# A change to a kernel

A Trainium2 kernel in Tile. Each change is traced through the code before it is run; then its result is given, and at the end why.

## The inputs

From the reference program:

~~~python
D_MODEL = 1024
BATCH = 1
SEQ = 256
DEPTH = 1
HG_HEADS = 4
HG_HEAD_K = 128
HG_HEAD_V = 128
HG_KEY = HG_HEADS * HG_HEAD_K
HG_VAL = HG_HEADS * HG_HEAD_V
GLA_HEADS = 4
GLA_HEAD_K = 64
GLA_HEAD_V = 128
GLA_KEY = GLA_HEADS * GLA_HEAD_K
GLA_VAL = GLA_HEADS * GLA_HEAD_V
GLA_GATE_RANK = 16
GLA_GATE_NORMALIZER = 16.0
MIX_WIDTH = HG_VAL + GLA_VAL
IN_SPLITS = (HG_KEY, HG_KEY, HG_VAL, HG_VAL, GLA_KEY, GLA_KEY, GLA_VAL, GLA_GATE_RANK, GLA_VAL)
IN_WIDTH = sum(IN_SPLITS)
CHUNK = 64
PEER_HEADS = 8
PEER_N_KEYS = 128
PEER_N_EXPERTS = PEER_N_KEYS * PEER_N_KEYS
PEER_QUERY_DIM = 256
PEER_HALF = PEER_QUERY_DIM // 2
PEER_TOPK = 16
PEER_BLOCK = 128
EPS = 1e-6
N_BRANCH = 4
BRANCH_W = D_MODEL // 2
DN_HEADS = 4
DN_DK = BRANCH_W // DN_HEADS
DN_DV = BRANCH_W // DN_HEADS
DN_CHUNK = 64
CONV_W = 4
GM_GROUPS = 4
GM_CH = BRANCH_W // GM_GROUPS
GM_CHUNK = 128
SW_HEADS = 8
SW_KV_HEADS = 2
SW_HD = BRANCH_W // SW_HEADS
SW_WINDOW = 128
SW_BLOCK = 128
MEM_LEN = 256
def setup_inputs(seed=0):
    out = dict(first_inputs(seed))
    for name, value in second_inputs(seed + 1).items():
        if name != "x":
            out[name + "_2"] = value
    return out
def setup_inputs(seed=0):
    import zlib
    import numpy as np
    out = dict(_drawn_inputs(seed))
    spreads = {}
    factors = {'hg_lower_logits': 4.292,
     'hg_norm_g': 3.03,
     'gla_norm_g': 2.877,
     'norm_mem_2': 6.334,
     'sinks_2': 120.897,
     'dn_norm_2': 4.532,
     'gm_norm_2': 8.0,
     'spatial_b_2': 5.462,
     'norm2_g': 2.878}
    for name, (base, spread) in spreads.items():
        noise = np.random.default_rng([zlib.crc32(name.encode()), seed]).standard_normal(out[name].shape)
        drawn = base * np.exp(spread * noise) if base else spread * noise
        out[name] = __import__('jax').numpy.asarray(drawn.astype(out[name].dtype))
    for name, factor in factors.items():
        out[name] = (out[name] * factor).astype(out[name].dtype)
    return out
~~~

## The kernel

This version passes the check below. Parts that the changes do not touch are left out, as marked.

~~~python
from contextlib import ExitStack
import numpy as np
import concourse.bass as bass
import concourse.tile as tile
from concourse import mybir
from concourse._compat import with_exitstack
F32 = mybir.dt.float32
F32R = mybir.dt.float32r
BF = mybir.dt.bfloat16
I32 = mybir.dt.int32
U32 = mybir.dt.uint32
AF = mybir.ActivationFunctionType
OP = mybir.AluOpType
AX = mybir.AxisListType
PSUM = bass.MemoryType.PSUM
P = 128
T = 256
NB = T // P
D = 1024
KC = D // P
EPS = 1e-6
NEG = -1.0e30
AHEAD, LAG = (3, 4), (2, 3)
N_SLOT, N_PAIR = 28, 6
N_EARLY, N_LATE = 8, 4
SLOT_US = 2.7
ZW = 7.0
SHARE, AH, LAST = 2, 2, 4
SC_OF = (0, 1, 2, 3, 4, 6, 5, 7)
LEVELS = (1, 2, 4, 8, 16, 32, 64)
C_N1, C_NP, C_NM, C_BG, C_HG, C_CW, C_SB = 0, 8, 16, 24, 26, 34, 82
C_END = 86
R_HN, R_GN, R_DN, R_AL, R_DT, R_SK = 0, 128, 256, 384, 388, 392
R_END = R_GM = 400
M_ID, M_TRI, M_LOW, M_UP = 0, 1, 2, 3
(G_IN, G_V, G_G, G_OUT, G_Q, G_OUT2, G_MEM, G_QKV, G_SWQ, G_XMQ, Z_GU, Z_GV, G_AGAIN, Z_GZ, Z_SW, Z_XM, Z_DN, G_GATE,
 G_O2, G_END) = (0, 3, 5, 7, 9, 12, 15, 17, 20, 21, 22, 23, 24, 29, 30, 31, 32, 33, 45, 47)
AGAIN = G_AGAIN - G_QKV
STREAM = (*range(12), 7, 8, *range(12, 22), *range(15, 20), *range(22, 40))
SPLIT = ((G_IN, G_Q), (Z_GU, G_AGAIN), (Z_GZ, G_END))
UP_B, UP_C, UP_M, UP_A = 0, 1, 2, 3
def run(*gens):
    live = list(gens)
    while live:
        for g in list(live):
            try:
                next(g)
            except StopIteration:
                live.remove(g)
def weave(main, fill, rate):
    due, more, i = 0.0, True, 0
    for waits in main:
        if waits is True:
            next(fill)
            yield
            continue
        due += rate(i) if callable(rate) else rate
        i += 1
        while more and due >= 1.0:
            due -= 1.0
            try:
                next(fill)
# ... lines 63 to 68 left out
    def go(f):
        try:
            r = next(f)
            wake[f] = now + (gap if r is None else step if r is True else r)
        except StopIteration:
            del wake[f]
# ... lines 75 to 84 left out
def until(d, *keys):
    for _ in range(10000):
        if all(k in d for k in keys):
            return
        yield True
    raise KeyError(keys)
def chain(*gens):
    for g in gens:
        yield from g
@with_exitstack
def kernel_body(ctx, tc, I, out, dbg=None):
    nc = tc.nc
    dbg = dbg or {}
    V, S, G, TE = nc.vector, nc.scalar, nc.gpsimd, nc.tensor
    cpool = ctx.enter_context(tc.tile_pool(name="consts", bufs=1))
    big = ctx.enter_context(tc.tile_pool(name="big", bufs=N_SLOT))
    pairs = ctx.enter_context(tc.tile_pool(name="pairs", bufs=N_PAIR))
    work = ctx.enter_context(tc.tile_pool(name="work", bufs=2))
    psum = ctx.enter_context(tc.tile_pool(name="psum", bufs=3, space=PSUM))
    first, late = ctx.enter_context(ExitStack()), {}
    early = first.enter_context(tc.tile_pool(name="early", bufs=N_EARLY))
    ctx.enter_context(tc.manual_schedule())
    def slot(name, dt=F32):
        return big.tile([P, 1024], dt, tag="slot", name=name)
    def slot3(name, n, w=P, dt=F32):
        return slot(name, dt)[:, :n * w].rearrange("p (a b) -> p a b", b=w)
    def early3(name, n, w=P, dt=F32):
        t = early.tile([P, 1024], dt, tag="early", name=name)
        return t[:, :n * w].rearrange("p (a b) -> p a b", b=w)
    turn = {"at": 0, "ring": N_PAIR}
    def pair(name, dt=F32):
        k = turn["at"] % turn["ring"]
        turn["at"] += 1
        return (pairs if k < N_PAIR else late["pairs"]).tile([P, 2048], dt, tag="pair", name=name)
    def more_pairs():
        first.close()
        late["pairs"] = ctx.enter_context(tc.tile_pool(name="late", bufs=N_LATE))
        turn.update(at=N_PAIR, ring=N_PAIR + N_LATE)
    def dump(name, ap, view):
        if name in dbg:
            nc.sync.dma_start(out=view(dbg[name]), in_=ap)
    raw, parts = {}, {}
    state = {"next": 0, "cut": 0, "depth": 8, "ahead": N_PAIR - 2, "share": 2}
    def is_split(i):
        return any(4 * a <= i < 4 * b for a, b in SPLIT)
    def chunks(t):
        return t.rearrange("p (c n) -> p c n", c=2)
    def load_to(n, queue=nc.sync):
        while state["next"] < min(n, 4 * G_END):
            i = state["next"]
            raw[i] = slot(f"w{i}")
            queue.dma_start(out=raw[i], in_=I["wts"][4 * STREAM[i // 4] + i % 4])
            state["next"] += 1
    def cut(x, hi, lo, eng=None):
        S.copy(hi, x)
        (eng or V).tensor_tensor(out=lo, in0=x, in1=hi.bitcast(F32), op=OP.subtract)
    def cut_to(n, eng=None):
        for i in range(state["cut"], min(n, state["next"])):
            if is_split(i):
                if i // 4 in (Z_GV, G_O2 + 1):
                    hi, lo = slot(f"wh{i}", F32R), slot(f"wl{i}", F32R)
                else:
                    wp = pair(f"wp{i}", F32R)
                    hi, lo = wp[:, :1024], wp[:, 1024:]
                cut(raw[i], hi, lo, eng or (G if state["pool"] and i % state["share"] == 0 else V))
                parts[i] = chunks(hi), chunks(lo)
        state["cut"] = max(state["cut"], min(n, state["next"]))
    def wt(g, c):
        i = 4 * g + c // 2
        load_to(i + 1 + state["depth"])
        cut_to(i + 1 + state["ahead"])
        return chunks(raw[i])[:, c % 2]
    def wt2(g, c):
        wt(g, c)
        return [p[:, c % 2] for p in parts[4 * g + c // 2]]
    xv = I["x"].rearrange("o (b p) d -> p (o b) d", p=P)
    xr = [slot(f"x{b}") for b in range(NB)]
    mats = cpool.tile([P, 4, P], F32, name="mats")
    ident, tri, low, up = [mats[:, i] for i in range(4)]
    chan = cpool.tile([P, C_END], F32, name="chan")
    lvl = cpool.tile([P, 7, P], F32, name="lvl")
    w_low = slot("w_low")
    w_glow, w_gup = w_low[:, :KC * 16].rearrange("p (c n) -> p c n", c=KC), w_low[:16, 512:768]
    rows = cpool.tile([P, R_END], F32, name="rows")
# ... lines 169 to 179 left out
    def row(i, name, queue=S):
        t = slot(name)
        queue.dma_start(out=t, in_=I["gains"][i:i + 1].to_broadcast([P, D]))
        return t
    one = cpool.tile([P, 1], F32, name="one")
    V.memset(one, 1.0)
    warm = cpool.tile([P, 1], F32, name="warm")
    S.activation(warm, one, AF.Exp)
    mhalf = cpool.tile([P, 1], F32, name="mhalf")
    V.memset(mhalf, -0.5)
    iota16 = cpool.tile([P, 16], BF, name="iota16")
    G.iota(iota16, pattern=[[1, 16]], base=0, channel_multiplier=0, allow_small_or_imprecise_dtypes=True)
    def bank(name, tag="pj"):
        return psum.tile([P, 512], F32, tag=tag, name=name)
    def bank4(name, tag="ps"):
        return bank(name, tag).rearrange("p (a b) -> p a b", b=P)
    def small(name, *shape, dt=F32, bufs=2):
        return work.tile([P, *shape], dt, tag=name, name=name, bufs=bufs)
    def rstd(ss, n, scale, name, eps=EPS):
# ... lines 199 to 211 left out
        return r
    state.update(pool=True, pe=0.0)
    def pe(us):
        state["pe"] += us
    def row_rstd(x, width, name, junk=None):
        ss = small("ss", 1)
        j = slot(f"{name}_sq") if junk is None else junk
        S.activation(j[:, :width], x, AF.Square, accum_out=ss)
        return rstd(ss, 1, 1.0 / width, name)
    def rstd2(ss):
        t = small("rst2", 2)
        V.tensor_scalar(t[:, 0:1], ss[:, 0:1], ss[:, 1:2], EPS, op0=OP.add, op1=OP.add)
        G.tensor_tensor(out=t[:, 1:2], in0=t[:, 0:1], in1=mhalf, op=OP.pow)
        return t[:, 1:2]
    def halves_rstd(x, junk, adds, meanwhile=lambda: None):
        ss = small("ssh", 2)
        for nh in range(2):
            s = slice(nh * 512, (nh + 1) * 512)
            adds[nh](s)
            S.activation(junk[:, s], x[:, s], AF.Square, scale=D ** -0.5, accum_out=ss[:, nh:nh + 1])
        r = rstd2(ss)
        meanwhile()
        return r
    def transposed(x, put, n=KC, scale=None):
        for h in range(n // 4):
            pt = bank4("pt")
            for c in range(4):
                cc = 4 * h + c
                if scale is None:
                    TE.transpose(pt[:, c], x[:, cc * P:(cc + 1) * P], ident)
                else:
                    TE.matmul(pt[:, c], x[:, cc * P:(cc + 1) * P], scale, start=True, stop=True)
            pe(1.1)
            yield
            put(h, pt)
        yield
    def put_into(dst):
        def put(h, pt):
            o = dst[:, 4 * h:4 * h + 4]
            if h % 2:
                V.tensor_copy(o, pt)
            else:
                S.copy(o, pt)
        return put
    def gained(o, pt, gain, h):
        V.tensor_tensor(out=o, in0=pt, in1=gain[:, 4 * h:4 * h + 4, None].to_broadcast([P, 4, P]), op=OP.mult)
    def mm3(ps, first, second, start, stop):
        (fh, fl), (sh, sl) = first, second
        TE.matmul(ps, fh, sh, start=start, stop=False)
        TE.matmul(ps, fh, sl, start=False, stop=False)
        TE.matmul(ps, fl, sh, start=False, stop=stop)
    def proj_tok(g, xT, name, n=KC, c0=0, w0=0):
        ps = bank(name)
        for c in range(n):
            x = xT(c0 + c)
            if isinstance(x, tuple):
                mm3(ps, x, wt2(g, w0 + c), c == 0, c == n - 1)
            else:
                TE.matmul(ps, x, wt(g, w0 + c), start=c == 0, stop=c == n - 1)
                pe(0.9)
            if c % 2:
                yield
        return ps
    def proj_chan(ps, g, cb, xT):
        s = slice(cb * P, (cb + 1) * P)
        for c in range(KC):
            x = xT(c)
            if isinstance(x, tuple):
                mm3(ps, [w[:, s] for w in wt2(g, c)], x, c == 0, c == KC - 1)
            else:
                TE.matmul(ps, wt(g, c)[:, s], x, start=c == 0, stop=c == KC - 1)
                pe(0.244)
    def scaled(x, name):
        xs = slot(f"{name}_s")
        r = row_rstd(x, D, name, xs)
        V.tensor_scalar(xs, x, r, None, op0=OP.mult)
        return xs
# ... lines 289 to 293 left out
        def put(h, pt):
            t = xT[b][:, 4 * h:4 * h + 4]
            if b == 0:
                gained(t, pt, chan[:, C_N1:C_N1 + 8], h)
            else:
                for c in range(4):
                    S.activation(t[:, c], pt[:, c], AF.Copy, scale=chan[:, C_N1 + 4 * h + c:C_N1 + 4 * h + c + 1])
            cut(t, xh[h][:, :, tb], xl[h][:, :, tb])
        xs = scaled(xr[b], f"n1{b}")
        yield
        yield from transposed(xs, put)
    def xT_all(c):
        return xh[c // 4][:, c % 4], xl[c // 4][:, c % 4]
    def xT_of(b):
        def f(c):
            return tuple(t[c // 4][:, c % 4, b * P:(b + 1) * P] for t in (xh, xl))
        return f
    lb = cpool.tile([P, 8, 4], F32, name="lb")
    l0, l1 = chan[:, C_HG:C_HG + 4], chan[:, C_HG + 4:C_HG + 8]
    fb, fa, nfb = lb[:, 5], lb[:, 6], lb[:, 7]
    gls_ = slot3("gls", 2 * KC, 16, F32R)
    gls = gls_[:, :KC], gls_[:, KC:]
    def bounds():
        V.tensor_tensor(out=lb[:, 0], in0=l0, in1=l1, op=OP.max)
        V.tensor_tensor(out=lb[:, 1], in0=l0, in1=lb[:, 0], op=OP.subtract)
        V.tensor_tensor(out=lb[:, 2], in0=l1, in1=lb[:, 0], op=OP.subtract)
        S.activation(lb[:, 1:3], lb[:, 1:3], AF.Exp)
        V.tensor_tensor(out=lb[:, 3], in0=lb[:, 1], in1=lb[:, 2], op=OP.add)
        V.reciprocal(lb[:, 4], lb[:, 3])
        V.tensor_tensor(out=fb, in0=lb[:, 2], in1=lb[:, 4], op=OP.mult)
        V.tensor_scalar(fb, fb, 0.5, None, op0=OP.mult)
        V.tensor_tensor(out=fa, in0=lb[:, 1], in1=lb[:, 4], op=OP.mult)
        V.tensor_tensor(out=fa, in0=fa, in1=fb, op=OP.add)
        V.tensor_scalar(nfb, fb, -1.0, None, op0=OP.mult)
        cut(w_glow, gls[0], gls[1])
    q1 = [early3(f"q1{b}", 6) for b in range(NB)]
    k1 = [early3(f"k1{b}", 6) for b in range(NB)]
    f1 = [early3(f"f1{b}", 6) for b in range(NB)]
    v1 = [slot3(f"v1{b}", 8) for b in range(NB)]
    og = [slot3(f"og{b}", 8) for b in range(NB)]
    def chan_pair(g, hh, name):
        ps = bank(name)
        for j in range(2):
            proj_chan(ps[:, j * T:(j + 1) * T], g, 2 * hh + j, xT_all)
        return ps
    def by_block(ap, b):
        return ap.rearrange("p (j b t) -> p j b t", j=2, b=NB)[:, :, b]
    def front_chan():
        two = psum.tile([P, 2, 512], F32, tag="acc", bufs=1, name="hf")
        pss = [bank("hf"), bank("hf"), two[:, 0], two[:, 1]]
        for c in range(KC):
            for cb in range(4):
                mm3(pss[cb][:, :T], [w[:, cb * P:(cb + 1) * P] for w in wt2(G_IN, c)], xT_all(c), c == 0, c == KC - 1)
        for h in range(4):
            th = small("th", 512)[:, :T]
            S.activation(th, pss[h][:, :T], AF.Tanh, scale=0.5)
            for b in range(NB):
                t = th[:, b * P:(b + 1) * P]
                V.tensor_scalar(f1[b][:, h], t, fb[:, h:h + 1], fa[:, h:h + 1], op0=OP.mult, op1=OP.add)
                V.tensor_scalar(k1[b][:, h], t, nfb[:, h:h + 1], fb[:, h:h + 1], op0=OP.mult, op1=OP.add)
        yield
        state["ahead"] = N_PAIR - 2
        ps = bank("glow")
        for c in range(KC):
            mm3(ps[:16, :T], [w[:, c] for w in gls], xT_all(c), c == 0, c == KC - 1)
        glow = slot("glow")[:16, :T]
        V.tensor_copy(glow, ps[:16, :T])
        for hh in range(2):
            ps = chan_pair(G_IN + 1, hh, "hq")
            th = small("th", 512)
            S.activation(th, ps, AF.Tanh, scale=0.5)
            ph = slot("ph")[:, :512]
            S.activation(ph, ps, AF.Copy, scale=0.5)
            for b in range(NB):
                V.scalar_tensor_tensor(q1[b][:, 2 * hh:2 * hh + 2], by_block(th, b), 1.0, by_block(ph, b),
                                       op0=OP.add, op1=OP.mult)
            if hh == 0:
                pz = bank("gz")
                for j in range(2):
                    TE.matmul(pz[:, j * T:(j + 1) * T], w_gup[:, j * P:(j + 1) * P], glow, start=True, stop=True)
                za, zm = small("th", 512), slot("zm")[:, :512]
                for j in range(2):
                    bg = chan[:, C_BG + j:C_BG + j + 1]
                    s = slice(j * T, (j + 1) * T)
                    S.activation(za[:, s], pz[:, s], AF.Abs, bias=bg)
                    V.tensor_scalar(zm[:, s], pz[:, s], bg, 0.0, op0=OP.add, op1=OP.min)
                S.activation(za, za, AF.Exp, scale=-1.0)
                S.activation(za, za, AF.Ln, bias=one)
                V.tensor_tensor(out=zm, in0=zm, in1=za, op=OP.subtract)
                for b in range(NB):
                    S.activation(f1[b][:, 4:6], by_block(zm, b), AF.Exp, scale=1.0 / 16.0)
            yield
        ps = chan_pair(G_IN + 2, 0, "gq")
        for b in range(NB):
            S.activation(q1[b][:, 4:6], by_block(ps, b), AF.Copy, scale=64.0 ** -0.5)
        yield
        ps = chan_pair(G_IN + 2, 1, "gk")
        for b in range(NB):
            S.copy(k1[b][:, 4:6], by_block(ps, b))
        yield
    def gate_tok(dst, ps, gain):
        th = small("th", 512)
        S.activation(th, ps, AF.Tanh, scale=0.5)
        V.scalar_tensor_tensor(th, th, 1.0, ps, op0=OP.add, op1=OP.mult)
        V.tensor_tensor(out=dst, in0=th.rearrange("p (h d) -> p h d", h=4),
                        in1=gain[:, None, :].to_broadcast([P, 4, P]), op=OP.mult)
    def front_both(g, put):
        ps = [bank("vg") for _ in range(NB)]
        for c in range(KC):
            w = wt2(g, c)
            for b in range(NB):
                mm3(ps[b], xT_of(b)(c), w, c == 0, c == KC - 1)
            yield
        for b in range(NB):
            put(b, ps[b])
        yield
    def front_v(half):
        def put(b, ps):
            S.copy(v1[b][:, 4 * half:4 * half + 4], ps.rearrange("p (h d) -> p h d", h=4))
        yield from front_both(G_V + half, put)
    def front_gate(b):
        for half in range(2):
            ps = yield from proj_tok(G_G + half, (lambda c: xT[b][:, c]) if b else xT_of(b), "g")
            gate_tok(og[b][:, 4 * half:4 * half + 4], ps, rows[:, (R_HN, R_GN)[half]:(R_HN, R_GN)[half] + P])
            yield
    s1 = slot3("s1", 8)
    G.memset(s1[:, 4:8], 0.0)
    def head_rows(h):
        return (h, 0, P) if h < 4 else (4 + (h - 4) // 2, 64 * (h % 2), 64 * (h % 2) + 64)
    def halves(t, m):
        v = t.rearrange("p a (n two m) -> p a n two m", two=2, m=m)
        return v[:, :, :, 0], v[:, :, :, 1]
    mx = {}
    def mixer_levels(b, lag):
        q, k, pfx = q1[b], k1[b], f1[b]
        new = early3 if b else slot3
        sc, sfx, ql, kl = new("sc", 8), new("sfx", 6), new("ql", 6), early3("kl", 6)
        fill = G if b == 0 else V
        fill.memset(sfx, 1.0)
        fill.memset(ql, 0.0)
        fill.memset(kl, 0.0)
        todo = []
        def scores(level, kt, qt):
            m = LEVELS[level - 1] if level else 0
            for i0, hs in ((0, (0, 1, 2, 3)), (4, (4, 6)), (6, (5, 7))):
                ps = bank4("lv")
                n = len(hs)
                ps, o = ps[:, :n], sc[:, i0:i0 + n]
                if m:
                    ps = ps[:, :, :P // 2].rearrange("p a (n m) -> p a n m", m=m)
                    o = halves(o, m)[1]
                    mask = halves(lvl[:, level - 1:level], m)[1].to_broadcast([P, n, P // (2 * m), m])
                else:
                    mask = mats[:, M_ID:M_ID + 1].to_broadcast([P, n, P])
                for j, h in enumerate(hs):
                    t, p0, p1 = head_rows(h)
                    q_ = halves(qt[p0:p1, t:t + 1], m)[1][:, 0] if m else qt[p0:p1, t]
                    TE.matmul(ps[:, j], kt[p0:p1, t], q_, start=True, stop=True)
                todo.append((level, o, mask, ps))
            pe(1.6)
        def place():
            for level, o, m, ps in todo:
                if level:
                    V.copy_predicated(o, m.bitcast(I32), ps)
                else:
                    V.tensor_tensor(out=o, in0=ps, in1=m, op=OP.mult)
            todo.clear()
        scores(0, k, q)
        yield
        for m in LEVELS:
            sh = [P, 6, P // (2 * m), m]
            (p0, p1), (s0, _) = halves(pfx, m), halves(sfx, m)
            V.tensor_tensor(out=halves(ql, m)[1], in0=halves(q, m)[1], in1=p1, op=OP.mult)
            if m > 1:
                V.tensor_tensor(out=halves(kl, m)[0], in0=halves(k, m)[0], in1=s0, op=OP.mult)
            place()
            V.tensor_tensor(out=s0, in0=s0, in1=p1[:, :, :, m - 1:m].to_broadcast(sh), op=OP.mult)
            V.tensor_tensor(out=p1, in0=p1, in1=p0[:, :, :, m - 1:m].to_broadcast(sh), op=OP.mult)
            for _ in range(lag):
                yield
            scores(1 + LEVELS.index(m), kl if m > 1 else k, ql)
            if b:
                yield
        yield
        place()
        if b + 1 < NB:
            V.tensor_tensor(out=kl, in0=k, in1=sfx, op=OP.mult)
        if b:
            V.tensor_tensor(out=ql, in0=q, in1=pfx, op=OP.mult)
        mx[b] = sc, ql, kl
        yield
    def mixer_state(b):
        kl, ql = mx[b][2], early3("kT", 6)
        for g0, g1 in ((0, 4), (4, 6)):
            pt = bank4("kst_p")
            for t in range(g0, g1):
                TE.transpose(pt[:, t - g0], kl[:, t], ident)
            S.copy(ql[:, g0:g1], pt[:, :g1 - g0])
        yield
        for g in range(2):
            pt = bank4("st_p")
            for hh in range(4):
                t, p0, p1 = head_rows(4 * g + hh)
                TE.matmul(pt[p0:p1, hh], ql[:, t, p0:p1], v1[b][:, 4 * g + hh], start=True, stop=True)
            if g == 0:
                S.copy(s1[:, 0:4], pt)
            else:
                for hh in range(4):
                    p0 = 64 * (hh % 2)
                    S.copy(s1[p0:p0 + 64, 4 + hh], pt[p0:p0 + 64, hh])
        yield
    def mixer_out(b):
        sc, ql, _ = mx[b]
        mix = slot("mix") if b else early.tile([P, 1024], F32, tag="early", name="mix")
        ss = small("ss8", 8)
        pos = []
        for g in range(2):
            po = bank4("o1")
            pos.append(po)
            for hh in range(4):
                h = 4 * g + hh
                TE.matmul(po[:, hh], sc[:, SC_OF[h]], v1[b][:, h], start=True, stop=not b)
                if b:
                    TE.matmul(po[:, hh], ql[:, head_rows(h)[0]], s1[:, h], start=False, stop=True)
                    pe(0.5)
        if b:
            more_pairs()
            state["late"] = 1
        yield
        mixes = [mix[:, 512 * g:512 * g + 512].rearrange("p (a b) -> p a b", a=4) for g in range(2)]
        rs = []
        for g, po in enumerate(pos):
            sq = small("th", 512).rearrange("p (a b) -> p a b", a=4)
            S.activation(sq, po, AF.Square)
            V.tensor_reduce(out=ss[:, 4 * g:4 * g + 4], in_=sq, axis=AX.X, op=OP.add)
            if b == 0:
                rs.append(rstd(ss[:, 4 * g:4 * g + 4], 4, 1.0 / P, "on"))
                if g == 0:
                    V.tensor_tensor(out=mixes[g], in0=po, in1=og[b][:, 0:4], op=OP.mult)
        if b:
            r8 = rstd(ss, 8, 1.0 / P, "on")
            rs = r8[:, 0:4], r8[:, 4:8]
        for g, (m, r) in enumerate(zip(mixes, rs)):
            if b or g:
                V.tensor_tensor(out=m, in0=pos[g], in1=og[b][:, 4 * g:4 * g + 4], op=OP.mult)
            V.tensor_tensor(out=m, in0=m, in1=r[:, :, None].to_broadcast([P, 4, P]), op=OP.mult)
        yield
        mixT = slot3("mixT", 8) if b else (early3("mixh", 8, P, F32R), early3("mixl", 8, P, F32R))
        yield
        def put(h, pt):
            cut(pt, *[t[:, 4 * h:4 * h + 4] for t in mixT])
        yield from transposed(mix, put_into(mixT) if b else put)
        for nh in range(2):
            ps = yield from proj_tok((G_OUT2 if b else G_OUT) + nh, lambda c: mixT[:, c] if b else tuple(t[:, c] for t in mixT), "wo")
            o = xr[b][:, nh * 512:(nh + 1) * 512]
            V.tensor_tensor(out=o, in0=ps, in1=o, op=OP.add)
            if b == 0:
                if nh == 0:
                    hn[b], score["ss"] = slot("hn0"), small("ssh", 2)
                S.activation(hn[b][:, nh * 512:(nh + 1) * 512], o, AF.Square, scale=D ** -0.5,
                             accum_out=score["ss"][:, nh:nh + 1])
                load_to(4 * G_Q + 2 + 2 * nh)
            yield
        dump("h1", xr[b], lambda d: d[b * P:(b + 1) * P])
    idx = [cpool.tile([P, 8, 16], I32, name=f"idx{b}") for b in range(NB)]
    gw = [cpool.tile([P, 8, 16], F32, name=f"gw{b}") for b in range(NB)]
    act = cpool.tile([P, 8, 16], F32, name="act")
    hn, hnT, rowt, score = {}, {}, {}, {}
    def load_keys():
        rowt["n2"] = row(0, "row_n2")
        sk = [slot3(f"skT{i}", 8) for i in range(2)]
        for i in range(2):
            S.dma_start(out=sk[i], in_=I["skT"][:, i * 1024:(i + 1) * 1024].rearrange("p (h n) -> p h n", h=8))
        rowt["sk"] = sk
    def peer_norm(b):
        if b:
            hn[b] = slot(f"hn{b}")
            r = row_rstd(xr[b], D, "n2", hn[b])
            V.scalar_tensor_tensor(hn[b], xr[b], r, rowt["n2"], op0=OP.mult, op1=OP.mult)
        else:
            r = rstd2(score["ss"])
            for s in (slice(0, 512), slice(512, D)):
                V.scalar_tensor_tensor(hn[b][:, s], xr[b][:, s], r, rowt["n2"][:, s], op0=OP.mult, op1=OP.mult)
        hnT[b] = slot3(f"hnT{b}", 8)
        yield
        yield from transposed(hn[b], put_into(hnT[b]))
    def top8(src, vals, idxs, i):
        o = slice(8 * i, 8 * i + 8)
        if i:
            V.match_replace(out=src, in_to_replace=vals[:, 0:8], in_values=src, imm_value=-3.0e38)
        V.max(out=vals[:, o], in_=src)
        V.max_index(idxs[:, o], vals[:, o], src)
    def peer_scores(b, h):
        if b and (b, h // 4) not in score:
            score[b, h // 4] = slot3(f"score{h // 4}", 8)
        pq = bank("pq")
        for j in range(2):
            g, cb = divmod(2 * h + j, 4)
            proj_chan(pq[:, j * P:(j + 1) * P], G_Q + g + 2 * (g > 2), cb, lambda c: hnT[b][:, c])
            yield
        qT = small("qT", 2, P)
        S.copy(qT, pq[:, :2 * P].rearrange("p (j t) -> p j t", j=2))
        yield
        psc = bank4("psc")
        for j in range(2):
            k = 2 * h + j
            TE.matmul(psc[:, j], qT[:, j], rowt["sk"][k // 8][:, k % 8], start=True, stop=True)
        s = score[b, h // 4][:, 2 * (h % 4):2 * (h % 4) + 2] if b else small("sc2", 2, P)
        S.copy(s, psc[:, :2])
        score[b, "of", h] = s[:, 0], s[:, 1]
        yield
    def first_scores():
        ps = [bank("pq"), bank("pq")]
        qT = [small("qT", 2, P)[:, j] for j in range(2)]
        for j in range(2):
            proj_chan(ps[j][:, :P], G_Q, j, lambda c: hnT[0][:, c])
        psc = [bank("psc", "ps")[:, :P] for j in range(2)]
        for j in range(2):
            S.copy(qT[j], ps[j][:, :P])
            TE.matmul(psc[j], qT[j], rowt["sk"][0][:, j], start=True, stop=True)
        score[0, "of", 0] = psc
    routed = {}
    def peer_select(b, h):
        yield from until(score, (b, "of", h))
        s = score[b, "of", h]
        tv, ti = small("tv", 2, 16), small("ti", 2, 16, dt=U32)
        for j in range(2):
            for i in range(2):
                top8(s[j], tv[:, j], ti[:, j], i)
            yield
        cand = small("cand", 16, 16, bufs=1)
        best, pos = small("best", 16), small("pos", 16, dt=U32)
        V.tensor_tensor(out=cand, in0=tv[:, 0, :, None].to_broadcast([P, 16, 16]),
                        in1=tv[:, 1, None, :].to_broadcast([P, 16, 16]), op=OP.add)
        flat = cand.rearrange("p a b -> p (a b)")
        tif = small("tif", 2, 16, dt=BF)
        def places(c0, c1):
            n, c = c1 - c0, slice(c0, c1)
            pa = small("pa", 2, 16, dt=U32)[:, :, :n]
            V.tensor_single_scalar(pa[:, 0], pos[:, c], 4, op=OP.logical_shift_right)
            V.tensor_single_scalar(pa[:, 1], pos[:, c], 15, op=OP.bitwise_and)
            paf = small("paf", 2, 16, dt=BF)[:, :, :n]
            V.tensor_copy(paf, pa)
            sel = small("sel", 2, 16)[:, :, :n]
            oh = small("oh", 2, 16, 16, bufs=1, dt=BF)[:, :, :n]
            V.tensor_tensor(out=oh, in0=iota16[:, None, None, :].to_broadcast([P, 2, n, 16]),
                            in1=paf[:, :, :, None].to_broadcast([P, 2, n, 16]), op=OP.is_equal)
            V.tensor_tensor(out=oh, in0=oh, in1=tif[:, :, None, :].to_broadcast([P, 2, n, 16]), op=OP.mult)
            V.tensor_reduce(out=sel, in_=oh, axis=AX.X, op=OP.add)
            V.scalar_tensor_tensor(idx[b][:, h, c], sel[:, 0], 128.0, sel[:, 1], op0=OP.mult, op1=OP.add)
        top8(flat, best, pos, 0)
        V.tensor_copy(tif, ti)
        first = (b, h) == (0, 0)
        if first:
            places(0, 8)
        top8(flat, best, pos, 1)
        yield
        nm, es, ex = small("nm", 1), small("es", 1), small("ex", 16)
        S.activation(nm, best[:, 0:1], AF.Copy, scale=-1.0)
        S.activation(ex, best, AF.Exp, bias=nm, accum_out=es)
        places(8 if first else 0, 16)
        routed[b, h] = True
        yield
        V.reciprocal(es, es)
        V.tensor_scalar(gw[b][:, h], ex, es, None, op0=OP.mult)
        routed[b, h, "w"] = True
        yield
    def gather(b, h, s):
        t = pair("uv")
        G.indirect_dma_start(out=t, out_offset=None, in_=I["peer_uv"],
                             in_offset=bass.IndirectOffsetOnAxis(ap=idx[b][:, h, s:s + 1], axis=0))
        return t
    acc = {}
    all_slots = [(b, h, s) for b in range(NB) for h in range(8) for s in range(16)]
    def on_dve(b, h, s):
        if b and h == 0 and s < 2 or b == NB - 1 and h == 7 and s >= 8:
            return s % 2 == 0 or h == 0
        return s % 5 == 4
    def peer():
        n = len(all_slots)
        on_pe = [[x for x in all_slots if x[0] == b and not on_dve(*x)] for b in range(NB)]
        tiles, wv, dg = {}, {}, {}
        dots = diags = sums = 0
        for i in range(n + AHEAD[1] + LAG[1]):
            ahead, lag = AHEAD[state["late"]], LAG[state["late"]]
            state["left"] = n + ahead + lag - i
            if i < n:
                yield from until(routed, all_slots[i][:2])
                tiles[i] = gather(*all_slots[i])
            while dots < min(n, i - ahead + 1):
                b, h, s = all_slots[dots]
                t = tiles[dots][:, :D]
                V.scalar_tensor_tensor(t, t, 1.0, hn[b], op0=OP.mult, op1=OP.mult,
                                       accum_out=act[:, h, s:s + 1])
                yield from until(routed, (b, h, "w"))
                ge, wv[dots] = small("ge", 1), small("wv", 1, bufs=6)
                S.activation(ge, act[:, h, s:s + 1], AF.Gelu)
                S.activation(wv[dots], ge, AF.Copy, scale=gw[b][:, h, s:s + 1])
                dots += 1
            while diags < min(dots, i - ahead - lag + 3):
                if not on_dve(*all_slots[diags]):
                    dg[diags] = small("dg", P, bufs=3)
                    S.activation(dg[diags], ident, AF.Copy, scale=wv[diags])
                diags += 1
            while sums < min(diags, i - ahead - lag + 1):
                b, h, s = x = all_slots[sums]
                t = tiles.pop(sums)[:, D:]
                if on_dve(*x):
                    V.scalar_tensor_tensor(xr[b], t, wv[sums], xr[b], op0=OP.mult, op1=OP.add)
                else:
                    if x == on_pe[b][0]:
                        acc[b] = psum.tile([P, 2, 512], F32, tag="acc", bufs=1, name=f"acc{b}")
                    for nh in range(2):
                        TE.matmul(acc[b][:, nh], dg[sums], t[:, nh * 512:(nh + 1) * 512],
                                  start=x == on_pe[b][0], stop=x == on_pe[b][-1])
                    pe(1.8)
                if b == NB - 1 and h == 7 and 8 <= s < 12:
                    load_to(4 * Z_GU + 2 * (s - 7), S)
                if b and h == 0 and s == 1:
                    run(peer_out(b - 1))
                    routed["out", b - 1] = True
                sums += 1
            if n <= i < n + 4:
                cut_to(4 * Z_GU + 1 + i - n, G if i % 2 else V)
            yield
    def gathers(main, routes, rate, others):
        credit, due, i = 0.0, 0.0, 0
        for waits in main:
            if waits is True:
                if next(routes, True) is True:
                    next(others)
                continue
            due += rate(i)
            i += 1
            while due >= 1.0:
                due -= 1.0
                next(routes, None)
            credit = min(credit + SLOT_US, 2 * SLOT_US) - state["pe"]
            state["pe"] = 0.0
            while credit > 0 and state["left"] > LAST:
                if next(others, True) is True:
                    break
                credit -= max(state["pe"], 0.6)
                state["pe"] = 0.0
        yield from others
    def last_out(b):
        x, junk, a, nf = xr[b], hn[b], acc[b], rowt["nf"]
        def add(s):
            V.tensor_tensor(out=x[:, s], in0=x[:, s], in1=a.rearrange("p a n -> p (a n)")[:, s], op=OP.add)
        def scale(s):
            V.scalar_tensor_tensor(x[:, s], x[:, s], r, nf[:, s], op0=OP.mult, op1=OP.mult)
        r = halves_rstd(x, junk, (add, add))
        cut_to(4 * Z_GV + 1, G)
        yield
        r2 = halves_rstd(x, junk, (scale, scale), lambda: cut_to(4 * Z_GV + 2, V))
        dump("x2", x, lambda d: d[b * P:(b + 1) * P])
        dr = small("dg", P, bufs=3)
        V.tensor_scalar(dr, ident, r2, None, op0=OP.mult)
        cut_to(4 * Z_GV + 4, G)
        yield
        hT[b] = slot3(f"hT{b}", 8)
        hh2[b] = slot3(f"hh{b}", 8, P, F32R), slot3(f"hl{b}", 8, P, F32R)
        def put(h, pt):
            s = slice(4 * h, 4 * h + 4)
            gained(hT[b][:, s], pt, chan[:, C_NP:C_NP + 8], h)
            cut(hT[b][:, s], *[t[:, s] for t in hh2[b]])
        yield from transposed(x, put, scale=dr)
    def peer_out(b):
        V.tensor_tensor(out=xr[b], in0=xr[b], in1=acc[b].rearrange("p a n -> p (a n)"), op=OP.add)
        r = row_rstd(xr[b], D, "nf")
        yield
        V.scalar_tensor_tensor(xr[b], xr[b], r, rowt["nf"], op0=OP.mult, op1=OP.mult)
        dump("x2", xr[b], lambda d: d[b * P:(b + 1) * P])
        yield
    mk, mv = {}, {}
    def memory():
        memT = []
        for b in range(NB):
            t = slot(f"mem{b}")
            S.dma_start(out=t, in_=I["mem"].rearrange("o (b p) d -> p (o b) d", p=P)[:, b])
            memT.append(slot3(f"memT{b}", 8))
            def put(h, pt):
                gained(memT[b][:, 4 * h:4 * h + 4], pt, chan[:, C_NM:C_NM + 8], h)
            ts = scaled(t, f"nm{b}")
            yield
            yield from transposed(ts, put)
        mk[0] = slot3("mk", 4, T)
        for b in range(NB):
            ps = bank("mk")
            for j in range(4):
                proj_chan(ps[:, j * P:(j + 1) * P], G_MEM, j, lambda c: memT[b][:, c])
                yield
            S.copy(mk[0][:, :, b * P:(b + 1) * P], ps.rearrange("p (j t) -> p j t", j=4))
        mv[0] = slot3("mv", 2, 512)
        for b in range(NB):
            ps = yield from proj_tok(G_MEM + 1, lambda c: memT[b][:, c], "mv")
            S.copy(mv[0][:, b], ps)
            yield
    hT, hh2 = {}, {}
    B2 = {}
    def pre2(b):
        hT[b] = slot3(f"hT{b}", 8)
        def put(h, pt):
            s = slice(4 * h, 4 * h + 4)
            gained(hT[b][:, s], pt, chan[:, C_NP:C_NP + 8], h)
        xs = scaled(xr[b], f"np{b}")
        yield
        yield from transposed(xs, put)
    def pre2_cut(b):
        hh2[b] = slot3(f"hh{b}", 8, P, F32R), slot3(f"hl{b}", 8, P, F32R)
        cut(hT[b], *hh2[b])
    def h_of(b):
        return lambda c: hT[b][:, c]
    def h2_of(b):
        return lambda c: (hh2[b][0][:, c], hh2[b][1][:, c])
    tail3 = {}
    def qkv(b):
        qkvT = []
        for g in range(3):
            ps = bank("qkv")
            for cb in range(4):
                proj_chan(ps[:, cb * P:(cb + 1) * P], G_QKV + b * AGAIN + g, cb, h_of(b))
                yield
            yield
            raw_ = slot("qkvr")[:, :4 * (P + 3)].rearrange("p (a b) -> p a b", a=4)
            S.copy(raw_[:, :, 3:], ps.rearrange("p (a b) -> p a b", a=4))
            if b:
                V.tensor_copy(raw_[:, :, :3], tail3[b - 1, g])
            else:
                V.memset(raw_[:, :, :3], 0.0)
            if b + 1 < NB:
                tail3[b, g] = cpool.tile([P, 4, 3], F32, name=f"tail{b}{g}")
                V.tensor_copy(tail3[b, g], raw_[:, :, P:P + 3])
            dst = slot3(f"qkvT{b}{g}", 4)
            for cb in range(4):
                cw = chan[:, C_CW + 4 * (4 * g + cb):C_CW + 4 * (4 * g + cb) + 4]
                S.activation(dst[:, cb], raw_[:, cb, 0:P], AF.Copy, scale=cw[:, 0:1])
                for tap in range(1, 4):
                    V.scalar_tensor_tensor(dst[:, cb], raw_[:, cb, tap:tap + P], cw[:, tap:tap + 1],
                                           dst[:, cb], op0=OP.mult, op1=OP.add)
                if cb % 2:
                    yield
            th = small("th", 512).rearrange("p (a b) -> p a b", b=P)
            S.activation(th, dst, AF.Tanh, scale=0.5)
            V.scalar_tensor_tensor(dst, th, 1.0, dst, op0=OP.add, op1=OP.mult)
            qkvT.append(dst)
            yield
        B2["qkvT", b] = qkvT
    def small_proj(b):
        ws = B2["w_small"]
        ps = bank("swk")
        for c in range(KC):
            TE.matmul(ps[:, 256:384], ws[c // 3][:, c % 3, 0:P], hT[b][:, c], start=c == 0, stop=c == KC - 1)
        for c in range(KC):
            TE.matmul(ps[:, :136], hT[b][:, c], ws[c // 3][:, c % 3, P:P + 136],
                      start=c == 0, stop=c == KC - 1)
        yield
        k, v, ba = small("swk", P), small("swv", P), small("ba", 8)
        S.copy(k, ps[:, 256:384])
        S.copy(v, ps[:, :P])
        V.tensor_copy(ba, ps[:, P:P + 8])
        B2["swk", b], B2["swv", b], B2["ba", b] = k, v, ba
        yield
    def q_proj(g, name, b):
        dst = slot3(f"{name}{b}", 4)
        ps = bank(name)
        for j in range(4):
            proj_chan(ps[:, j * P:(j + 1) * P], g + b * AGAIN, j, h_of(b))
            yield
        S.copy(dst, ps.rearrange("p (j t) -> p j t", j=4))
        B2[name, b] = dst
    def z_silu(z, name, bs=range(NB), gain=None):
        for b in bs:
            if (name, b // 2) not in B2:
                B2[name, b // 2] = slot3(f"{name}_t", 2, 512)
            dst = B2[name, b // 2][:, b % 2]
            ps = yield from proj_tok(z, h2_of(b), name)
            if gain is not None:
                gate_tok(dst.rearrange("p (h d) -> p h d", h=4), ps, gain)
            else:
                th = small("th", 512)
                S.activation(th, ps, AF.Tanh, scale=0.5)
# ... lines 876 to 879 left out
    def delta_gates(b):
# ... lines 881 to 895 left out
        yield
        ps = bank4("gc")
        TE.matmul(ps[:, 0, 0:4], tri, g, start=True, stop=True)
        TE.matmul(ps[:, 0, 4:8], one.to_broadcast([P, P]), g, start=True, stop=True)
        pr = bank4("gcr")
        for h in range(4):
            TE.matmul(pr[:, h], g[:, h:h + 1].to_broadcast([P, P]), tri, start=True, stop=True)
# ... lines 903 to 921 left out
    def deltanet(b):
# ... lines 923 to 925 left out
        X = slot3("X", 8)
        S.activation(X[:, 0:4], qT_, AF.Square)
        S.activation(X[:, 4:8], kT_, AF.Square)
        yield 5.0
        ps = bank4("l2p")
        for i in range(8):
            TE.matmul(ps[:, 0, i:i + 1], X[:, i], one, start=True, stop=True)
# ... lines 933 to 938 left out
        for i, src in ((1, kT_), (0, qT_)):
            pr = bank4("l2r")
            for h in range(4):
                TE.matmul(pr[:, h], rs[:, 4 * i + h:4 * i + h + 1].to_broadcast([P, P]), ident,
# ... lines 943 to 947 left out
        LL = slot3("L", 8)
        L, LT, Lm = LL[:, 4:8], LL[:, 0:4], LL[:, 4:8]
        pk = bank4("kk")
        for h in range(4):
            TE.matmul(pk[:, h], kn[:, h], kn[:, h], start=True, stop=True)
        yield
        for h in range(4):
            V.scalar_tensor_tensor(L[:, h], pk[:, h], beta[:, h:h + 1], dL[:, h], op0=OP.mult, op1=OP.mult)
        pq = bank4("kq")
        for h in range(4):
            TE.matmul(pq[:, h], kn[:, h], qn[:, h], start=True, stop=True)
        yield
        V.tensor_tensor(out=dT, in0=pq, in1=dT, op=OP.mult)
        pt = bank4("LT")
        for h in range(4):
            TE.transpose(pt[:, h], L[:, h], ident)
# ... lines 964 to 967 left out
        def level(i):
            V.tensor_tensor(out=Lm, in0=LT, in1=lvl[:, i - 1:i].to_broadcast([P, 4, P]), op=OP.mult)
        level(1)
        V.tensor_tensor(out=X[:, 4:8], in0=idb, in1=Lm, op=OP.subtract)
        yield
        pt = bank4("X2")
        for h in range(4):
            TE.transpose(pt[:, h], X[:, 4 + h], ident)
# ... lines 976 to 980 left out
        for i in range(2, 8):
            p1 = bank4("LX")
            for h in range(4):
                TE.matmul(p1[:, h], Lm[:, h], X[:, h], start=True, stop=True)
# ... lines 985 to 988 left out
            yield
            p3 = bank4("XLXT")
            for h in range(4):
                TE.matmul(p3[:, h], t1[:, h], X[:, 4 + h], start=True, stop=True)
            lo, hi = [h_[:, 0:4] for h_ in halves(X, LEVELS[i - 1])][0], [h_[:, 4:8] for h_ in halves(X, LEVELS[i - 1])][1]
            if i < 7:
                p2 = bank4("XLX")
                for h in range(4):
                    TE.matmul(p2[:, h], X[:, 4 + h], t1[:, h], start=True, stop=True)
# ... lines 998 to 1002 left out
            yield
        pt = bank4("vt")
        for h in range(4):
            TE.transpose(pt[:, h], vT_[:, h], ident)
# ... lines 1007 to 1010 left out
        if b:
            ks, qs = bank4("kS"), bank4("qS")
            for h in range(4):
                TE.matmul(ks[:, h], kn[:, h], st[0][:, h], start=True, stop=True)
# ... lines 1015 to 1021 left out
        yield
        pv = bank4("vn")
        for h in range(4):
            TE.matmul(pv[:, h], X[:, 4 + h], R[:, h], start=True, stop=True)
        yield
        S.copy(vn, pv)
        yield
        po = bank4("do")
        for h in range(4):
            TE.matmul(po[:, h], dT[:, h], vn[:, h], start=True, stop=True)
# ... lines 1032 to 1048 left out
        if b + 1 < NB:
            pt = bank4("kt")
            for h in range(4):
                TE.transpose(pt[:, h], kn[:, h], ident)
# ... lines 1053 to 1055 left out
            yield
            ps = bank4("S")
            for h in range(4):
                TE.matmul(ps[:, h], X[:, h], vn[:, h], start=True, stop=True)
# ... lines 1060 to 1068 left out
            V.tensor_tensor(out=y, in0=y, in1=B2[z, "of", b], op=OP.mult)
# ... lines 1070 to 1073 left out
        def put(h, pt):
            cut(pt, *parts_)
        yield from transposed(y, put, n=4)
        yT[b, n] = parts_
    def spatial_u(z, name, bs=range(NB)):
        for b in bs:
            if (name, 0) not in B2:
                B2[name, 0] = slot3(name, NB, 512)
            ps = yield from proj_tok(z, h2_of(b), "gm")
            S.activation(B2[name, 0][:, b], ps, AF.Gelu_apprx_tanh)
            B2[name, "of", b] = B2[name, 0]
            yield
    def spatial(b):
# ... lines 1087 to 1092 left out
        yield 8.0
        ps = bank4("sp")
        for g in range(4):
            TE.matmul(ps[:, g], B2["swT"][:, g], v[:, g * P:(g + 1) * P], start=True, stop=True)
# ... lines 1097 to 1103 left out
    def sliding(b):
# ... lines 1105 to 1108 left out
        for kv in range(2):
            p0, p1 = 64 * kv, 64 * kv + 64
            own = bank4("own")
            for g in range(4):
                TE.matmul(own[:, g], q[p0:p1, g], B2["swk", b][p0:p1], start=True, stop=True)
            prev = B2["neg"].to_broadcast([P, 4, P])
            if b:
                prev = bank4("prev")
                for g in range(4):
                    TE.matmul(prev[:, g], q[p0:p1, g], B2["swk", b - 1][p0:p1], start=True, stop=True)
# ... lines 1119 to 1139 left out
        for kv in range(2):
            pT = slot3("swpT", 8)
            pTs.append(pT)
            pt = bank4("swt")
            for g in range(4):
                TE.transpose(pt[:, g], sc[:, 4 * kv + g], ident)
# ... lines 1146 to 1164 left out
    def memory_attn(b):
# ... lines 1166 to 1170 left out
        for hp in range(2):
# ... lines 1172 to 1184 left out
            yield
            pt = bank4("mt")
            for j in range(4):
                TE.transpose(pt[:, j], s[:, j // 2, (j % 2) * P:(j % 2 + 1) * P], ident)
# ... lines 1189 to 1191 left out
        yield
        po = bank4("mo")
        for h in range(4):
            for j in range(2):
# ... lines 1196 to 1204 left out
    def gate_proj(n):
        for b in range(NB):
            gates[b, n] = slot(f"gate{b}{n}")
        for nh in range(2):
            for b in range(NB):
                ps = yield from proj_tok(G_GATE + 3 * n + nh, h2_of(b), "gate")
                S.activation(gates[b, n][:, nh * 512:(nh + 1) * 512], ps, AF.Tanh, scale=0.5)
                yield
# ... lines 1213 to 1230 left out
    def finish_T(b):
        fin[b] = slot3(f"mh{b}", 8, P, F32R), slot3(f"ml{b}", 8, P, F32R)
        def put(h, pt):
            hi, lo = [t[:, 4 * h:4 * h + 4] for t in fin[b]]
            S.activation(hi, pt, AF.Copy, scale=0.5)
            V.scalar_tensor_tensor(lo, pt, 0.5, hi.bitcast(F32), op0=OP.mult, op1=OP.subtract)
        yield from transposed(mg[b], put)
# ... lines 1238 to 1254 left out
    def both(f, *a, **k):
        for b in range(NB):
            yield from f(*a, b, **k)
# ... lines 1258 to 1263 left out
    state.update(ahead=3, share=3)
# ... lines 1265 to 1267 left out
    state.update(depth=7, ahead=3)
# ... lines 1269 to 1273 left out
    def after(g, n, k):
        for h, m in ((g, n), (rest, k)):
            for _ in range(m):
                next(h, None)
# ... lines 1278 to 1286 left out
    state.update(pool=False, ahead=0, depth=2)
    def step(f, *a):
        f(*a)
        yield
    def block2_consts():
# ... lines 1292 to 1296 left out
        neg = cpool.tile([P, 1, 1], F32, name="neg")
# ... lines 1298 to 1303 left out
    def routes():
        for h in range(1, 8):
            if h >= 6:
                yield from until(score, "mixed")
            yield from peer_scores(0, h)
            yield from peer_select(0, h)
        for h in range(8):
            yield from peer_select(1, h)
# ... lines 1312 to 1348 left out
    state.update(depth=4, ahead=3)
# ... lines 1350 to 1371 left out
    def tail_rest():
        yield from sliding(1)
        yield from both(branch_T, UP_C, z="zsw")
        yield from memory_attn(1)
        yield from both(branch_T, UP_M, z="zxm")
    def tail_spatial(b):
        yield from spatial(b)
        yield from branch_T(UP_B, b, "zgm")
    def tail_delta():
        yield from deltanet(1)
        yield from both(branch_T, UP_A, z="zdn")
# ... lines 1383 to 1390 left out
    def tiles(w):
        k, n = w.shape
        return (w.reshape(k // 256, 2, P, n // 512, 512).transpose(3, 0, 2, 1, 4)
                .reshape(-1, P, 1024))
# ... lines 1395 to 1409 left out
    def kmajor(m):
        k, n = m.shape
        return np.ascontiguousarray(m.reshape(k // P, P, n).transpose(1, 0, 2).reshape(P, -1))
    def cols(v):
        return v.reshape(-1, P).T
# ... lines 1415 to 1439 left out
def kernel(**inputs):
# ... lines 1441 to 1444 left out
    for name, v in pack(inputs).items():
        arrays[f"in_{name}_dram"] = v
        aps[name] = nc.dram_tensor(f"in_{name}_dram", v.shape, mybir.dt.from_np(v.dtype),
                                   kind="ExternalInput").ap()
    out = nc.dram_tensor("out_0_dram", (1, T, D), F32, kind="ExternalOutput").ap()
# ... lines 1450 to 1454 left out
~~~

## The check

Each version is built for the chip and then run in the instruction-level simulator with its race detector on. The run must end, and the outputs must be finite and agree with the reference within bounds. A version can fail by a data race, a semaphore race, a deadlock, NaN or inf, wrong values, a read of memory that it has not written, or a refusal by the build. The simulator fills memory that was never written with NaN and refuses most reads of bytes that still belong to an earlier tile. Tile gives a tile its slot at its first write; tiles of one tag take their slots in the order in which the code first writes them, while other ready work may be reordered; a deadlock over slots is found when the kernel is built.

## Change 1, to the kernel above

~~~diff
--- before.py
+++ after.py
@@ -450,7 +450,7 @@
                     q_ = halves(qt[p0:p1, t:t + 1], m)[1][:, 0] if m else qt[p0:p1, t]
                     TE.matmul(ps[:, j], kt[p0:p1, t], q_, start=True, stop=True)
                 todo.append((level, o, mask, ps))
-            pe(1.6)
+            pe(3.0 if b else 1.6)
         def place():
             for level, o, m, ps in todo:
                 if level:
@@ -668,7 +668,7 @@
     def on_dve(b, h, s):
         if b and h == 0 and s < 2 or b == NB - 1 and h == 7 and s >= 8:
             return s % 2 == 0 or h == 0
-        return s % 5 == 4
+        return s % 5 == 4 and 8 * b + h < 13
     def peer():
         n = len(all_slots)
         on_pe = [[x for x in all_slots if x[0] == b and not on_dve(*x)] for b in range(NB)]
@@ -717,7 +717,7 @@
                 cut_to(4 * Z_GU + 1 + i - n, G if i % 2 else V)
             yield
     def gathers(main, routes, rate, others):
-        credit, due, i = 0.0, 0.0, 0
+        credit, due, i, state["pe"] = 0.0, 0.0, 0, 0.0
         for waits in main:
             if waits is True:
                 if next(routes, True) is True:
~~~

### Trace

1. Hunk 1: in `scores` of `mixer_levels`, `pe(1.6)` becomes `pe(3.0 if b else 1.6)`, a Python number in `state["pe"]`. Hunk 2: `on_dve` gains `and 8 * b + h < 13`; this moves gathered rows between the `V.scalar_tensor_tensor` into `xr[b]` and the `TE.matmul` into `acc[b]` (tag `acc`, two banks), and adds `dg` tiles. Hunk 3: `gathers` sets `state["pe"]` to 0.0 when it starts. No shape, index or semaphore is written differently.

2. Hunk 2, membership. `8 * b + h >= 13` means b=1, h=5, 6, 7. Formerly on Vector there by `s % 5 == 4`: h=5 and h=6 at s=4, 9, 14, and h=7 at s=4. For h=7, s>=8 the first `if` answers `s % 2 == 0`. Seven rows therefore move to TensorE. The heads of b=0 do not change.

3. Is the accumulation group still opened and closed once? `on_pe` is built by the same `on_dve`. For b=1, rows h=0, s=0 and 1 return True, so the first PE row is s=2: `start` falls there. The last is h=7, s=15 (odd): `stop` falls there. Both `nh` matmuls own a whole bank each, so no other start clears their written bits. Each row is added exactly once, in `acc` or in `xr`; `last_out` adds `acc[1]` afterwards. The sum is only regrouped.

4. Does `dg` with bufs=3 hold with longer PE runs? With late=1, ahead=4 and lag=3. At i=220, diags reaches 216 (indices to 215) while sums has covered up to index 212. Live at the moment of writing: 213, 214, 215, three tiles. The slot reused is that of 212, whose matmuls were emitted in the previous trip. The next trip sums 213 before 216 is made on the following one. The old code already had runs of four PE rows, s=0..3. Three is the maximum for any run length, so no slot cycle arises.

5. `wv` has bufs=6: dots reach i-4 and sums stand at i-7, so four are live. An `uv` tile lives from gather i to sum i-7: eight tiles, with a ring of ten. Moving the last reader of `t[:, D:]` from Vector to TensorE leaves that count alone. The new operands are float32 SBUF tiles of [128,128] and [128,512], the same kinds as neighbouring rows, and `dg[sums]` is written by the `S.activation` under the same predicate.

6. PSUM: `acc[1]` is first written after `run(peer_out(0))`, at sum s=1, which reads `acc[0]`. That order is untouched, so the single `acc` buffer is released by an earlier instruction.

7. Hunks 1 and 3 alter emission order. Formerly a debt remained from `transposed`, `proj_tok` and `scores`, perhaps tens of microseconds, delaying `others`; now they begin at the first slots, with `mixer_levels(1)` charged 8 * 3.0 = 24 in place of 12.8. Can a producer follow its consumer? Routes guard with `until(score, "mixed")` and `until(score, (b, "of", h))`, peer with `until(routed, ...)`; a True from peer makes `gathers` step routes, and then `others` only if routes yields True too or has ended. The dictionaries keep the order at any rate.

8. Can `more_pairs()` come too early? It closes `early` after the block-1 output matmuls have been emitted, and restarts the ring at 6: four late tiles, then the six old ones. With at most eight live, the seven youngest never block the reuse. An ahead/lag growth merely pauses dots and sums for two trips.

9. Can `others` running ahead overfill the 28 slots? Weights of groups 9 to 11 (12 slots) are read again by `peer_scores(1, h)`, so they stay live until then whether block 0 has scored or not. While OUT2 is projected, xr 2, n2 1, keys 2, hn0, hnT0, mixT and about three streamed weights bring this to about 23. The later `others` bodies are partly left out (`shadow`), so the true peak cannot be formed.

10. Can lagging hurt? Seven PE rows take 7 * 1.8 = 12.6 of credit near the end, and `load_to(4 * Z_GU + 2 * (s - 7), S)` runs at h=7 regardless. If groups 17 to 21 were unread then, slots could fill. About 110 trips of credit lie between the block-0 result and that point, against roughly 23 of projection cost for `qkv`, so those weights should be consumed; the order in `shadow` is not shown.

11. Weighing: values, groups and rings hold on every schedule. The riskiest new access is the TensorE read of `dg` for the moved rows, closed by `i - ahead - lag + 3` against bufs=3. The residual danger is a slot deadlock from the shifted interleaving. The forecast is a pass.

Verdict before the run: it passes the check (chance of passing: 77 in 100).

### Result

The version deadlocked.

~~~text
DeadlockException: Deadlock detected!
Tile psc_1574 (needed by I-1575, InstMatmult from kernel.py::600) is waiting for a slot of tag 'ps' of pool 'psum' (bufs=3); all of that tag's slots are held by lv_1489, lv_1494, lv_1497.
Tile uv_1590 (needed by I-1593, InstDMACopy from kernel.py::663) is waiting for a slot of tag 'pair' of pool 'pairs' (bufs=6); all of that tag's slots are held by uv_1470, uv_1500, uv_1526, uv_1546, uv_1561, uv_1579.
If the tiles on a line above must be live at the same time, raise bufs= for their tag or give some of them another tag.
  line 1450, in kernel: with tile.TileContext(nc) as tc:
~~~

## Trying a fix

All three `ps` banks hold `lv_1489`, `lv_1494`, `lv_1497`: one call of `scores` by `mixer_levels(1)`, kept in `todo` until the next `place()`. `psc_1574` is the score tile of `peer_scores` in `routes`. The numbers between them fit trips of `gathers` in which `others` made no step. The next step of `peer_select` puts its searches on Vector ahead of `place()`; they wait for `psc`, `psc` for a bank, and the banks for `place()`. TensorE stops, so the six `uv` tiles of tag `pair` stay held. Hunk 3 dropped the old debt and let the levels start among the early heads, likely earlier than before; `pe(3.0 if b else 1.6)` lengthens each pause. A repair has to keep `psc` behind the pending `place()`. A flag in `mx` does so at any pacing, without delaying `others`.

~~~diff
--- before.py
+++ after.py
@@ -451,4 +451,5 @@
                     TE.matmul(ps[:, j], kt[p0:p1, t], q_, start=True, stop=True)
                 todo.append((level, o, mask, ps))
+            mx["held"] = True
             pe(3.0 if b else 1.6)
         def place():
@@ -459,4 +460,5 @@
                     V.tensor_tensor(out=o, in0=ps, in1=m, op=OP.mult)
             todo.clear()
+            mx["held"] = False
         scores(0, k, q)
         yield
@@ -595,4 +597,6 @@
         S.copy(qT, pq[:, :2 * P].rearrange("p (j t) -> p j t", j=2))
         yield
+        while mx.get("held"):
+            yield True
         psc = bank4("psc")
         for j in range(2):
~~~

No `psc` is emitted while `lv` banks wait for `place()`, so the cycle over `ps` cannot form. If `peer` runs out of routed heads, the True from `routes` makes `gathers` step `others`, which reaches `place()`; the wait therefore ends. No tile is added. The remaining risk is the earlier start of `others`: the slots of `big`, or a bank held over a yield in left-out code, may show a fault that the first one hid. Chance of passing: 72 in 100.

The patched version passed the check.

The run confirms that holding `psc` back until `place()` clears `held` removes the deadlock; the patched version was not run on a chip. It cures the fault for the check. If `lag` is 0, not printed, `place()` and the next `scores` share a step, so head scoring loses its overlap with most of the levels. The message does not show the `peer_select` edge, and the earlier start of the levels guesses at left-out lines. Keeping `psc` behind the pending `place()` is enough, but "has to" is too strong: the wait for a bank becomes a cycle only when something queued on Vector ahead of `place()` waits, directly or through another engine, for `psc`. No run tested hunk 3 alone.

## Why change 1 failed

The rule is the message's: a tile gets no slot of `ps` while all three are held. The counts come from the code: `scores` fills three banks and `peer_scores` wants one more. The banks come free only when `place()` runs on Vector, so work queued there ahead of it that depends on `psc` closes the cycle. Before the change only pacing, with `pe(1.6)` and the starting `pe` value, kept that order from arising; `routes` has no wait for heads below 6. Hunk 2 touches only late rows.

On a chip. The build stops while the instructions are being ordered, so no program exists and nothing reaches a chip.

The trace in hindsight. Step 7 went wrong: "The dictionaries keep the order at any rate." They order producers and consumers of data, but not the claims of two generators on one pool tag. It treated `pe` as pacing only and did not ask what `mixer_levels` holds across its `yield`.

Step 6 looked at `acc` alone in PSUM. Listing the `ps` users would have shown three `lv` banks in `todo` over a yield and the request of `peer_scores` in `routes`.

Step 5's ring of ten holds for the moved rows, which come after `more_pairs()`; at the failure the ring is six, with six live. Step 4 has a slip: trip 220 itself sums 213, with the bound of three unaffected. Step 8 has another: when `ahead` grows from 3 to 4 and `lag` from 2 to 3, the sums pause for two trips but the dots for only one. In step 11, "rings hold on every schedule" is false for the three `ps` slots, though the step rightly named a slot deadlock as the residual danger. The slot shortage of `big` feared in steps 9 and 10 did not occur in the patched version, which keeps all three hunks.

To carry over. When a pacing cost or credit changes between interleaved generators, list for each pool tag what a paused generator still holds at every `yield`, and check whether another generator can ask for one more slot of that tag before it resumes. Such a request may simply wait; it deadlocks when the instruction that would free a slot is itself queued behind work that needs the new tile.
